# A change to a kernel

A Trainium2 kernel in Tile. Each change is traced through the code before it is run; then its result is given, and at the end why.

## The reference

~~~python
import numpy as np
def setup_inputs():
    B, S, D = (16, 2048, 1024)
    return {'x': np.random.randn(B, S, D).astype(np.float32), 'w': np.random.randn(D, D).astype(np.float32), 'decay': (0.9 * np.random.rand(D) + 0.05).astype(np.float32)}
def reference(x, w, decay):
    B, S, D = x.shape
    xw = x @ w
    out = np.zeros_like(xw)
    out[:, 0, :] = xw[:, 0, :].copy()
    for t in range(1, S):
        out[:, t, :] = decay[None, :] * out[:, t - 1, :] + xw[:, t, :]
    return out.astype(np.float32)
import numpy as _np_drawn
_drawn = setup_inputs
def setup_inputs():
    _np_drawn.random.seed(47498954)
    return _drawn()
~~~

## The kernel

This version passes the check below.

~~~python
import dataclasses
from contextlib import ExitStack
import concourse.bass as bass
import concourse.tile as tile
from concourse import mybir
from concourse._compat import with_exitstack
from concourse.masks import make_identity
FP32 = mybir.dt.float32
BF16 = mybir.dt.bfloat16
ALU = mybir.AluOpType
def _ap(ap_obj: bass.AP, new_ap, extra_offset=0):
    return dataclasses.replace(
        ap_obj,
        ap=[list(p) for p in new_ap],
        offset=ap_obj.offset + extra_offset,
    )
@with_exitstack
def kernel_body(
    ctx: ExitStack,
    tc: tile.TileContext,
    x: bass.AP,
    w: bass.AP,
    decay: bass.AP,
    out: bass.AP,
):
    nc = tc.nc
    pin = tc.keep_in_program_order
    B, S, D = x.shape
    assert w.shape == (D, D)
    NQ = 4
    P = 32
    CQ = D // NQ
    K = CQ // P
    M = K // 2
    TL = 512
    NJ = TL // P
    NC = S // TL
    R = K // 2
    CH = D // 2
    CR = CH // NQ
    const = ctx.enter_context(tc.tile_pool(name="const", bufs=1))
    sb = ctx.enter_context(tc.tile_pool(name="sb", bufs=1))
    psp = ctx.enter_context(tc.tile_pool(name="psp", bufs=1, space=bass.MemoryType.PSUM))
    turns = {}
    def ring(pool, name, count, shape, dtype=FP32):
        i = turns[name] = turns.get(name, -1) + 1
        return pool.tile(shape, dtype, name=f"{name}{i % count}")
    def quad(q):
        return slice(q * P, (q + 1) * P)
    chunks = [(b, c * TL) for b in range(B) for c in range(NC)]
    nch = len(chunks)
    groups = [[c, c + 1] for c in range(0, nch, 2)]
    for g in groups:
        assert chunks[g[0]][0] == chunks[g[1]][0]
    dec = const.tile([128, K], FP32, name="dec")
    dec2 = psp.tile([128, 512], FP32, name="dec2")
    wsb = const.tile([128, K, K, NQ, P], BF16, name="wsb")
    wcols = wsb.rearrange("p k (h r) q i -> p k h q r i", h=2)
    def ot_tile(nj):
        return ring(sb, "ot", 4, [128, nj, CR])
    xb_of = {}
    xw_of = {}
    xt_of = {}
    def load(c, q, j0=0, j1=NJ):
        b, t0 = chunks[c]
        if c not in xb_of:
            xb_of[c] = ring(sb, "xb", 3, [128, NJ, CQ], BF16)
        pin(nc.gpsimd.dma_start(
            out=xb_of[c][quad(q), j0:j1],
            in_=_ap(x, [[D, P], [P * D, j1 - j0], [1, CQ]],
                    (b * S + t0 + j0 * P) * D + q * CQ)))
    def turn(c, j0=0, j1=NJ):
        if c not in xw_of:
            xw_of[c] = ring(sb, "xw", 2, [128, M, NJ, P, 2], BF16)
        src = xb_of[c][:, j0:j1].rearrange("p j c -> p (j c)").bitcast(FP32)
        dst = xw_of[c].rearrange("p m j i e -> p (m j i e)").bitcast(FP32)
        pin(nc.vector.transpose(
            out=dst.rearrange("p (m j i) -> p j m i", m=M, i=P)[:, j0:j1],
            in_=src.rearrange("p (j m c) -> p j m c", m=M, c=P)))
    def part(c, copy, m0, m1, j0=0, j1=NJ):
        if c not in xt_of:
            xt_of[c] = ring(sb, "xt", 5, [128, M, 2, TL], BF16)
        src = xw_of[c][:, m0:m1, j0:j1].rearrange("p m j i e -> p m e (j i)")
        pin(copy(out=xt_of[c][:, m0:m1, :, j0 * P:j1 * P], in_=src))
    def matmul(ps, n, k, xt, t0=0, t1=TL, start=0):
        pin(nc.tensor.matmul(
            out=ps[:, t0:t1],
            lhsT=wsb[:, k, n].rearrange("p q i -> p (q i)"),
            rhs=xt[:, k // 2, k % 2, t0:t1],
            start=(k == 0 and t0 == start),
            stop=(k == K - 1),
        ))
    last = {}
    class Tile:
        def __init__(self, g, n, ps, ot):
            self.b, self.t0 = chunks[g[0]]
            self.T = TL * len(g)
            self.n, self.ps, self.ot = n, ps, ot
            self.final = g == [nch - 1]
            if len(g) == 2:
                self.paired = n % R != R - 1
            else:
                self.paired = n % 2 == 0 and not (self.final and n == K - 2)
            self.so = ring(sb, "so", 4, [128, 2 * TL + 2])
            self.prev = None if self.t0 == 0 else last[n]
            if self.t0 + self.T < S:
                last[n] = const.tile([128, 1], FP32, name=f"keep{n}", bufs=2)
                self.keep = last[n]
            else:
                self.keep = None
        def decayed(self, src):
            h = ring(sb, "h", 4, [128, TL])[:, 0:self.T // 2]
            pin(nc.scalar.activation(
                out=h, in_=src, func=mybir.ActivationFunctionType.Copy,
                scale=dec[:, self.n:self.n + 1]))
            return h
        def pair(self):
            if not self.paired:
                return
            T = self.T
            self.xs = ring(sb, "xs", 3, [128, 2 * TL])[:, 0:T]
            pin(nc.scalar.copy(out=self.xs, in_=self.ps))
            g = self.decayed(self.ps[:, 0:T:2])
            if self.prev is None:
                pin(nc.gpsimd.memset(self.so[:, 1:2], 0.0))
            else:
                pin(nc.scalar.copy(out=self.so[:, 1:2], in_=self.prev))
            pin(nc.gpsimd.tensor_tensor(
                out=self.xs[:, 1:T:2], in0=g, in1=self.xs[:, 1:T:2], op=ALU.add))
        def scan(self):
            T, n, so = self.T, self.n, self.so
            if self.paired:
                pin(nc.vector.tensor_tensor_scan(
                    out=so[:, 3:T + 2:2],
                    data0=dec2[:, n:n + 1].to_broadcast([128, T // 2]),
                    data1=self.xs[:, 1:T:2],
                    initial=0.0 if self.prev is None else self.prev,
                    op0=ALU.mult,
                    op1=ALU.add,
                ))
            else:
                parts = self.ps if isinstance(self.ps, tuple) else (self.ps,)
                size = T // len(parts)
                before = 0.0 if self.prev is None else self.prev
                for i, ps in enumerate(parts):
                    t = 2 + i * size
                    pin(nc.vector.tensor_tensor_scan(
                        out=so[:, t:t + size],
                        data0=dec[:, n:n + 1].to_broadcast([128, size]),
                        data1=ps,
                        initial=before,
                        op0=ALU.mult,
                        op1=ALU.add,
                    ))
                    before = so[:, t + size - 1:t + size]
        def complete(self):
            T, so = self.T, self.so
            if self.paired:
                h = self.decayed(so[:, 1:T + 1:2])
                pin(nc.gpsimd.tensor_tensor(
                    out=so[:, 2:T + 2:2], in0=h, in1=self.xs[:, 0:T:2], op=ALU.add))
            if self.keep is not None:
                pin(nc.scalar.copy(out=self.keep, in_=so[:, T + 1:T + 2]))
        def back(self):
            T, n = self.T, self.n
            pin(nc.vector.transpose(
                out=self.ot[:, :, n % R * P:(n % R + 1) * P],
                in_=self.so[:, 2:T + 2].rearrange("p (i t) -> p i t", t=P)))
            if self.final:
                if n % 2:
                    self.store(n - 1, n + 1)
            elif n % R == R - 1:
                self.store(n + 1 - R, n + 1)
        def store(self, n0, n1):
            c0 = n0 % R * P
            size = (n1 - n0) * P
            for q in (0, 2, 1, 3):
                pin(nc.sync.dma_start(
                    out=_ap(out, [[D, P], [P * D, self.T // P], [1, size]],
                            (self.b * S + self.t0) * D + n0 // R * CH + q * CR + c0),
                    in_=self.ot[quad(q), :, c0:c0 + size]))
    room = [ot_tile(2 * NJ).rearrange("p j c -> p (j c)") for _ in range(2)]
    size = M * CH
    stage = {(0, 0): room[0][:, 0:size],
             (0, 1): room[0][:, size:size * 3 // 2].bitcast(BF16),
             (1, 0): room[1][:, 0:size // 2].bitcast(BF16),
             (1, 1): room[1][:, size // 2:size].bitcast(BF16)}
    def load_w(queue, h, e):
        for q in range(NQ):
            pin(queue.dma_start(
                out=stage[h, e][quad(q)].rearrange("p (m d) -> p m d", m=M),
                in_=_ap(w, [[2 * D, P], [2 * P * D, M], [1, CH]],
                        (q * CQ + e) * D + h * CH)))
    def settle(h, e, m, copy):
        src = stage[h, e][:, m * CH:(m + 1) * CH]
        pin(copy(out=wcols[:, 2 * m + e, h],
                 in_=src.rearrange("p (q r i) -> p q r i", q=NQ, r=R)))
    idle = const.tile([128, TL], BF16, name="idle")
    spare = ring(psp, "spare", 1, [128, TL])
    rows = const.tile([128, 2, P], FP32, name="rows")
    pin(nc.vector.memset(idle, 0.0))
    pin(nc.vector.memset(rows, 0.0))
    for _ in range(34):
        pin(nc.tensor.matmul(out=spare, lhsT=idle[:, 0:128], rhs=idle, start=True, stop=True))
    H = NJ // 2
    halves = ((0, H), (H, NJ))
    load_w(nc.sync, 0, 0)
    for q in range(NQ):
        pin(nc.sync.dma_start(
            out=rows[q * P:q * P + R],
            in_=_ap(decay, [[P, R], [CH, 2], [1, P]], q * CR)))
    for j0, j1 in halves:
        for q in range(NQ):
            load(0, q, j0, j1)
    load_w(nc.gpsimd, 0, 1)
    for j0, j1 in halves:
        for q in range(NQ):
            load(1, q, j0, j1)
    load_w(nc.gpsimd, 1, 0)
    load_w(nc.gpsimd, 1, 1)
    for q in range(NQ):
        load(2, q)
    def enter(c, j0, j1):
        turn(c, j0, j1)
        part(c, nc.vector.tensor_copy, 0, 2, j0, j1)
        part(c, nc.scalar.copy, 2, M, j0, j1)
    for e in range(2):
        for m in range(M):
            settle(0, e, m, nc.vector.tensor_copy if m < M // 2 else nc.scalar.copy)
        if e == 0:
            for j0, j1 in halves:
                enter(0, j0, j1)
    cols = const.tile([128, 2, P], FP32, name="cols")
    pin(nc.vector.transpose(out=cols, in_=rows))
    pin(nc.vector.tensor_copy(
        out=dec.rearrange("p (h r) -> p h r", h=2), in_=cols[:, :, 0:R]))
    pin(nc.vector.tensor_tensor(out=dec2[:, 0:K], in0=dec, in1=dec, op=ALU.mult))
    for j0, j1 in halves:
        enter(1, j0, j1)
    for m in range(M):
        settle(1, 0, m, nc.vector.tensor_copy)
    agenda = {}
    loads = []
    def at(step, f, *args):
        agenda.setdefault(step, []).append(lambda: f(*args))
    def turn_and_load(c):
        turn(c)
        if 2 <= c < nch - 3:
            loads.extend((c + 3, q) for q in range(NQ))
    for m in range(M):
        at(0, settle, 1, 1, m, nc.vector.tensor_copy)
    steps = {2: (3, 3, 4), 3: (4, 5, 5), 4: (7, 8, 10)}
    for gi, g in enumerate(groups):
        for l, c in enumerate(g):
            if c > 1:
                ahead = (-7, -6, -4) if l else (-11, -10, -8)
                when = steps.get(c, [gi * K + s for s in ahead])
                at(when[0], turn_and_load, c)
                at(when[1], part, c, nc.scalar.copy, 0, 2)
                at(when[2], part, c, nc.scalar.copy, 2, M)
    waiting = []
    def behind(new):
        if new is not None:
            new.pair()
        before = waiting[-1] if waiting else None
        if before is not None and before.paired:
            before.scan()
        if new is not None and not new.paired:
            new.scan()
        if before is not None:
            before.complete()
        waiting.append(new)
        if len(waiting) == 4:
            waiting.pop(0)
        for tl, lag in ((waiting[0] if len(waiting) == 3 else None, True),
                        (before, False)):
            if tl is not None and tl.paired == lag:
                tl.back()
    loads.extend((c, q) for c in (3, 4) for q in range(NQ))
    slots = [(g, n) for g in groups[:-1] for n in range(K)]
    slots += [(groups[-1], n) for n in range(R)]
    slots += [([c], n) for c in groups[-1] for n in range(R, K)]
    for step, (g, n) in enumerate(slots):
        T = TL * len(g)
        if n % R == 0:
            ot = ot_tile(NJ * len(g))
        if step == 0:
            heads = [ring(psp, "ps", 3, [128, T]) for _ in range(3)]
            firsts = [ps[:, 0:TL] for ps in heads] + [spare]
            for j0, j1 in halves:
                for k in range(0, K, 2):
                    for i in range(R):
                        matmul(firsts[i], i, k, xt_of[0], j0 * P, j1 * P)
            for k in range(1, K, 2):
                for i in range(R):
                    matmul(firsts[i], i, k, xt_of[0])
            for j0, j1 in halves:
                for i in range(2):
                    for k in range(K):
                        matmul(heads[i][:, TL:T], i, k, xt_of[1], j0 * P, j1 * P, j0 * P)
        if step < R:
            if n < 3:
                ps, second = heads[n], heads[n][:, TL:T]
            else:
                second = ring(psp, "ps", 3, [128, TL])
                ps = (spare, second)
            if n >= 2:
                for k in range(K):
                    matmul(second, n, k, xt_of[1])
        else:
            if len(g) == 2 or n % R < 3:
                ps = ring(psp, "ps", 3, [128, T])
            else:
                ps = ring(psp, "spare", 1, [128, TL])
            for k in range(K):
                for l, c in enumerate(g):
                    matmul(ps[:, l * TL:(l + 1) * TL], n, k, xt_of[c])
        behind(Tile(g, n, ps, ot))
        for f in agenda.pop(step, []):
            f()
        for _ in range(2 if len(loads) > NQ else 1):
            if loads:
                load(*loads.pop(0))
    behind(None)
    behind(None)
    assert not agenda and not loads
_INS = ['x', 'w', 'decay']
_OUTS = [((16, 2048, 1024), 'float32')]
def kernel(**inputs):
    import numpy as _np
    import concourse.bacc as _bacc
    import concourse.tile as _tile
    from concourse import mybir as _mybir
    from concourse.bass_utils import run_bass_kernel_spmd as _run
    nc = _bacc.Bacc("TRN2", target_bir_lowering=False, num_devices=1)
    arrays, args = {}, []
    for name in _INS:
        a = _np.ascontiguousarray(inputs[name])
        if a.dtype.kind in "iu":
            a = a.astype(_np.int64)
        arrays[f"in_{name}_dram"] = a
        args.append(nc.dram_tensor(f"in_{name}_dram", a.shape, _mybir.dt.from_np(a.dtype), kind="ExternalInput").ap())
    for i, (shape, dtype) in enumerate(_OUTS):
        dt = _mybir.dt.from_np(_np.dtype(dtype))
        args.append(nc.dram_tensor(f"out_{i}_dram", shape, dt, kind="ExternalOutput").ap())
    with _tile.TileContext(nc) as tc:
        kernel_body(tc, *args)
    r = _run(nc, [arrays], core_ids=[0])
    got = tuple(r.results[0][f"out_{i}_dram"] for i in range(len(_OUTS)))
    return got[0]
~~~

## The check

Each version is built for the chip and then run in the instruction-level simulator with its race detector on. The run must end, and the outputs must be finite and agree with the reference within bounds. A version can fail by a data race, a semaphore race, a deadlock, NaN or inf, wrong values, a read of memory that it has not written, or a refusal by the build. The simulator fills memory that was never written with NaN and refuses most reads of bytes that still belong to an earlier tile. Tile gives a tile its slot at its first write; tiles of one tag take their slots in the order in which the code first writes them, while other ready work may be reordered; a deadlock over slots is found when the kernel is built. The race detector takes semaphore waits and drains, with what follows from them, as order. Queue order serves between TensorE's matmuls and transposes, except in the row-tile case below; on another engine it does not order a compute instruction's write after an earlier compute instruction's read, whatever the distance. It also counts as data races, when nothing orders them, two engines on one PSUM bank and 32-partition quadrant, reads included; two matmuls from different row tiles of one tiling mode into one bank and quadrant; and two Pool instructions in which different Q7 cores both read or both write the same 16 partitions, the cores being counted from each operand's start partition. A wait on an engine's compute instruction covers its earlier compute instructions. Most reads of SBUF or PSUM bytes last written under another tensor's name are refused, padding included.

## Change 1, to the kernel above

~~~diff
--- before.py
+++ after.py
@@ -92,15 +92,14 @@
         ))
     last = {}
     class Tile:
-        def __init__(self, g, n, ps, ot):
+        def __init__(self, g, n, ps, ot, there):
             self.b, self.t0 = chunks[g[0]]
             self.T = TL * len(g)
-            self.n, self.ps, self.ot = n, ps, ot
+            self.n, self.ps, self.ot, self.there = n, ps, ot, there
             self.final = g == [nch - 1]
-            if len(g) == 2:
-                self.paired = n % R != R - 1
-            else:
-                self.paired = n % 2 == 0 and not (self.final and n == K - 2)
+            self.paired = n % R != R - 1 and not (self.final and n == K - 2)
+            if len(tiles) in direct or len(tiles) - len(slots) in direct:
+                self.paired = False
             self.so = ring(sb, "so", 4, [128, 2 * TL + 2])
             self.prev = None if self.t0 == 0 else last[n]
             if self.t0 + self.T < S:
@@ -166,11 +165,11 @@
             pin(nc.vector.transpose(
                 out=self.ot[:, :, n % R * P:(n % R + 1) * P],
                 in_=self.so[:, 2:T + 2].rearrange("p (i t) -> p i t", t=P)))
-            if self.final:
-                if n % 2:
-                    self.store(n - 1, n + 1)
-            elif n % R == R - 1:
-                self.store(n + 1 - R, n + 1)
+            self.there.add(n)
+            size = 2 if self.final else R
+            n0 = n // size * size
+            if self.there.issuperset(range(n0, n0 + size)):
+                self.store(n0, n0 + size)
         def store(self, n0, n1):
             c0 = n0 % R * P
             size = (n1 - n0) * P
@@ -181,18 +180,20 @@
                     in_=self.ot[quad(q), :, c0:c0 + size]))
     room = [ot_tile(2 * NJ).rearrange("p j c -> p (j c)") for _ in range(2)]
     size = M * CH
-    stage = {(0, 0): room[0][:, 0:size],
-             (0, 1): room[0][:, size:size * 3 // 2].bitcast(BF16),
-             (1, 0): room[1][:, 0:size // 2].bitcast(BF16),
-             (1, 1): room[1][:, size // 2:size].bitcast(BF16)}
-    def load_w(queue, h, e):
+    stage = {(0, 0, 0): room[0][:, 0:size // 2],
+             (0, 0, M // 2): room[0][:, size // 2:size * 3 // 4].bitcast(BF16),
+             (0, 1, 0): room[0][:, size:size * 3 // 2].bitcast(BF16),
+             (1, 0, 0): room[1][:, 0:size // 2].bitcast(BF16),
+             (1, 1, 0): room[1][:, size // 2:size].bitcast(BF16)}
+    def load_w(queue, h, e, m0=0, m1=M):
         for q in range(NQ):
             pin(queue.dma_start(
-                out=stage[h, e][quad(q)].rearrange("p (m d) -> p m d", m=M),
-                in_=_ap(w, [[2 * D, P], [2 * P * D, M], [1, CH]],
-                        (q * CQ + e) * D + h * CH)))
+                out=stage[h, e, m0][quad(q)].rearrange("p (m d) -> p m d", m=m1 - m0),
+                in_=_ap(w, [[2 * D, P], [2 * P * D, m1 - m0], [1, CH]],
+                        (q * CQ + m0 * 2 * P + e) * D + h * CH)))
     def settle(h, e, m, copy):
-        src = stage[h, e][:, m * CH:(m + 1) * CH]
+        m0 = M // 2 if (h, e) == (0, 0) and m >= M // 2 else 0
+        src = stage[h, e, m0][:, (m - m0) * CH:(m - m0 + 1) * CH]
         pin(copy(out=wcols[:, 2 * m + e, h],
                  in_=src.rearrange("p (q r i) -> p q r i", q=NQ, r=R)))
     idle = const.tile([128, TL], BF16, name="idle")
@@ -204,7 +205,7 @@
         pin(nc.tensor.matmul(out=spare, lhsT=idle[:, 0:128], rhs=idle, start=True, stop=True))
     H = NJ // 2
     halves = ((0, H), (H, NJ))
-    load_w(nc.sync, 0, 0)
+    load_w(nc.sync, 0, 0, 0, M // 2)
     for q in range(NQ):
         pin(nc.sync.dma_start(
             out=rows[q * P:q * P + R],
@@ -212,6 +213,7 @@
     for j0, j1 in halves:
         for q in range(NQ):
             load(0, q, j0, j1)
+    load_w(nc.gpsimd, 0, 0, M // 2, M)
     load_w(nc.gpsimd, 0, 1)
     for j0, j1 in halves:
         for q in range(NQ):
@@ -224,12 +226,13 @@
         turn(c, j0, j1)
         part(c, nc.vector.tensor_copy, 0, 2, j0, j1)
         part(c, nc.scalar.copy, 2, M, j0, j1)
+    for m in range(2):
+        settle(0, 0, m, (nc.vector.tensor_copy, nc.scalar.copy)[m])
+    for j0, j1 in halves:
+        enter(0, j0, j1)
     for e in range(2):
-        for m in range(M):
-            settle(0, e, m, nc.vector.tensor_copy if m < M // 2 else nc.scalar.copy)
-        if e == 0:
-            for j0, j1 in halves:
-                enter(0, j0, j1)
+        for m in range(0 if e else 2, M):
+            settle(0, e, m, (nc.vector.tensor_copy, nc.scalar.copy)[m % 2])
     cols = const.tile([128, 2, P], FP32, name="cols")
     pin(nc.vector.transpose(out=cols, in_=rows))
     pin(nc.vector.tensor_copy(
@@ -239,51 +242,64 @@
         enter(1, j0, j1)
     for m in range(M):
         settle(1, 0, m, nc.vector.tensor_copy)
-    agenda = {}
-    loads = []
-    def at(step, f, *args):
-        agenda.setdefault(step, []).append(lambda: f(*args))
+    slots = [(g, n) for g in groups[:-1] for n in range(K)]
+    slots += [([c], n) for c in groups[-1] for n in range(K)]
+    tiles = []
     def turn_and_load(c):
         turn(c)
         if 2 <= c < nch - 3:
             loads.extend((c + 3, q) for q in range(NQ))
-    for m in range(M):
-        at(0, settle, 1, 1, m, nc.vector.tensor_copy)
-    steps = {2: (3, 3, 4), 3: (4, 5, 5), 4: (7, 8, 10)}
-    for gi, g in enumerate(groups):
-        for l, c in enumerate(g):
-            if c > 1:
-                ahead = (-7, -6, -4) if l else (-11, -10, -8)
-                when = steps.get(c, [gi * K + s for s in ahead])
-                at(when[0], turn_and_load, c)
-                at(when[1], part, c, nc.scalar.copy, 0, 2)
-                at(when[2], part, c, nc.scalar.copy, 2, M)
-    waiting = []
-    def behind(new):
-        if new is not None:
-            new.pair()
-        before = waiting[-1] if waiting else None
-        if before is not None and before.paired:
-            before.scan()
-        if new is not None and not new.paired:
-            new.scan()
-        if before is not None:
-            before.complete()
-        waiting.append(new)
-        if len(waiting) == 4:
-            waiting.pop(0)
-        for tl, lag in ((waiting[0] if len(waiting) == 3 else None, True),
-                        (before, False)):
-            if tl is not None and tl.paired == lag:
-                tl.back()
-    loads.extend((c, q) for c in (3, 4) for q in range(NQ))
-    slots = [(g, n) for g in groups[:-1] for n in range(K)]
-    slots += [(groups[-1], n) for n in range(R)]
-    slots += [([c], n) for c in groups[-1] for n in range(R, K)]
+    loads = [(c, q) for c in (3, 4) for q in range(NQ)]
+    deeds = {
+        "P": lambda s: tiles[s % len(slots)].pair(),
+        "S": lambda s: tiles[s % len(slots)].scan(),
+        "C": lambda s: tiles[s % len(slots)].complete(),
+        "B": lambda s: tiles[s % len(slots)].back(),
+        "T": turn_and_load,
+        "X": lambda c: part(c, nc.scalar.copy, 0, 2),
+        "Y": lambda c: part(c, nc.scalar.copy, 2, M),
+        "x": lambda c: part(c, nc.vector.tensor_copy, 0, 2),
+        "y": lambda c: part(c, nc.vector.tensor_copy, 2, M),
+        "W": lambda m: settle(1, 1, m, nc.vector.tensor_copy),
+        "w": lambda m: settle(1, 1, m, nc.scalar.copy),
+        "L": lambda i: load(*loads.pop(0)) if loads else None,
+    }
+    agenda = {
+        0: "P0 W0 W1 W2 W3 L L",
+        1: "P1 S0 L L",
+        2: "P2 S1 C0 L L",
+        3: "S2 S3 C1 C2 B0 B1 B3 L L",
+        4: "P4 C3 T2 X2 Y2 B2 L",
+        5: "P5 S4 C4 T3 X3 L",
+        6: "P6 S5 C5 Y3 B4 L",
+        7: "S6 S7 C6 B5 L",
+        8: "P8 C7 T4 X4 B6 B7 L",
+        -1: "S-1 C-2 B-2 C-1 B-1",
+    }
+    direct = ()
+    later = {10: ["Y4"]}
+    for c in range(5, nch):
+        first = c // 2 * K
+        ahead = (7, 6, 4) if c % 2 else (11, 10, 8)
+        for letter, a in zip("TXY", ahead):
+            later.setdefault(first - a, []).append(f"{letter}{c}")
+    def usual(s):
+        paired = [t.paired for t in tiles]
+        do = [f"P{s}"] if paired[s] else []
+        if paired[s - 1]:
+            do.append(f"S{s - 1}")
+        if not paired[s]:
+            do.append(f"S{s}")
+        do.append(f"C{s - 1}")
+        if paired[s - 2]:
+            do.append(f"B{s - 2}")
+        if not paired[s - 1]:
+            do.append(f"B{s - 1}")
+        return do + later.get(s, []) + ["L"] * (2 if len(loads) > NQ else 1)
     for step, (g, n) in enumerate(slots):
         T = TL * len(g)
         if n % R == 0:
-            ot = ot_tile(NJ * len(g))
+            ot, there = ot_tile(NJ * len(g)), set()
         if step == 0:
             heads = [ring(psp, "ps", 3, [128, T]) for _ in range(3)]
             firsts = [ps[:, 0:TL] for ps in heads] + [spare]
@@ -315,15 +331,11 @@
             for k in range(K):
                 for l, c in enumerate(g):
                     matmul(ps[:, l * TL:(l + 1) * TL], n, k, xt_of[c])
-        behind(Tile(g, n, ps, ot))
-        for f in agenda.pop(step, []):
-            f()
-        for _ in range(2 if len(loads) > NQ else 1):
-            if loads:
-                load(*loads.pop(0))
-    behind(None)
-    behind(None)
-    assert not agenda and not loads
+        tiles.append(Tile(g, n, ps, ot, there))
+        do = agenda.get(step, agenda.get(step - len(slots)))
+        for deed in usual(step) if do is None else do.split():
+            deeds[deed[0]](int(deed[1:] or 0))
+    assert not loads
 _INS = ['x', 'w', 'decay']
 _OUTS = [((16, 2048, 1024), 'float32')]
 def kernel(**inputs):
~~~

### Trace

1. The diff in order.
 - `Tile.__init__` gains `there`. `paired` becomes `n % R != R - 1` except final n=6, and `direct` can switch it off.
 - `back` adds n to `there` and stores only when a whole range is present (2 wide if final, otherwise R).
 - `stage[(0,0)]` splits into an fp32 half and a bf16 half, and `load_w`/`settle` take m0.
 - The second half of w(0,0) now loads on the gpsimd queue.
 - `settle` and `enter` are reordered, and `settle` alternates between vector and scalar.
 - `slots` now has both chunks of the last group single for all n.
 - `behind`, `at` and the agenda are replaced by a string table `deeds`/`agenda`, plus `usual(s)` and `later`.
 - The two trailing `behind(None)` calls go, and key -1 replaces them.

2. Staging sizes. `ot_tile(2*NJ)` has 32*128 = 4096 fp32 columns and size = 2048.
 - (0,0,0) is columns 0:1024 fp32, which is m=0,1 at 512 each.
 - (0,0,2) is columns 1024:1536 as bf16, 1024 elements, m=2,3. (0,1,0) is columns 2048:3072 as bf16, 2048 elements. Nothing overlaps.
 - The source row for m0=2 is q*256 + 128 + e, as the `2*P*m` stride requires.
 - The cast runs on gpsimd, where the Trainium skill's DMA page places casts; the fp32 half stays on sync. `settle` for m=2 reads offset 0 of the second piece. Names and bytes agree.

3. Is any weight read before `settle`? m=0,1 of (0,0) precede `enter(0)`. The later loop covers m=2,3 of e=0 and m=0..3 of e=1. (1,0) follows, and `W0..W3` come at step 0. Matmuls with n>=4 start at step 4. All weights are written first.

4. Loads and the xb ring (3).
 - Steps 0 to 3 pop all eight entries for chunks 3 and 4, whose slots 0 and 1 were turned in the prologue.
 - T2 at step 4 appends chunk 5 and one L follows. T3 at 5 appends chunk 6, and T4 at 8 appends chunk 7.
 - Pops by step 7 number four after the first eight, so chunk 5 is loaded before T5 at 16-7=9. By step 12 thirteen have popped, so chunks 6 and 7 are in before T6 at 13.
 - An entry for c+3 exists only after `turn(c)`, so no load is queued ahead of its slot's last read. T60 falls at 229 and appends chunk 63, and T63 is at 241. `assert not loads` holds.

5. xw (2) and xt (5).
 - T4 at 8 reuses the slot of chunk 2, whose Y is at 4. T5 at 9 reuses chunk 3's, with Y3 at 6. T6 at 13 follows Y4 at 10.
 - X5 at 10 takes the xt slot of chunk 0, last used by matmuls at step 7. X7 at 18 takes chunk 2's, last used at 15. X9 at 26 takes chunk 4's, last used at 23.
 - Step 8 needs chunks 2 and 3: Y2 is at 4, Y3 at 6. No cycle and no stale read.

6. Start-up tiles by hand.
 - S0 at 1, C0 at 2, B0 at 3; S1 at 2, C1 and B1 at 3; S2 and C2 at 3, B2 at 4.
 - S3 and B3 fall at 3, C3 at 4. Tile 3 is unpaired, so `complete` only copies keep and B3 may precede it.
 - 4: S5, C5, B6. 5: S6, C6, B7. 6: S7, C7, B8. 7: S7, C8, B8, where the figures are steps.
 - At step 9, `usual` gives P9 S8 C8 and no B7, which is already done. Each back is called once so far.
 - The store of tiles 0..3 fires at B2, when `there` is complete.

7. Could the so ring (4) or ps ring (3) deadlock? P4 needs B0 (step 3), P6 needs B2 (step 4), P8 needs B4 (step 6), S11 needs B7 (step 8). Each ps tile is read by P in its own step, or by S in its own step when unpaired, before the third later allocation. For the pieces at step 3, P0 precedes the reuse of ps0. Banks: 3*2 + spare + dec2 = 8. These orders are issue orders of pinned code with Tile's waits behind them, and they close the question.

8. A middle trip. At s=100 (n=4), `usual` gives P100, no S99 (n=3 is unpaired, scanned at 99), C99, B98, B99. This equals the old `behind`.

9. The tail. `slots` holds 248 + 16 = 264 entries. Steps 256..263 are chunk 63, n=0..7, with `final` true.
 - Pairing: n=4 (260) paired, n=5 (261) paired since 5%4=1, n=6 (262) and n=7 (263) unpaired.
 - Step 261: P261 S260 C260, and B259, which is unpaired.
 - Step 262 (`usual`): S261 S262 C261, B260 through `paired[s - 2]`, and no B261 because `paired[s - 1]` is true.
 - Step 263: `agenda.get(263, agenda.get(-1))` gives "S-1 C-2 B-2 C-1 B-1", that is S263 C262 B262 C263 B263.

10. Who calls B261? `usual(263)` would have, through `paired[s - 2]`, but key -1 replaces it. The string has no B-3, and nothing runs after the loop because the trailing `behind(None)` calls are gone. `direct = ()` leaves tile 261 paired, so the `not paired[s - 1]` branch at 262 does not save it. The back of tile 261 is never issued.

11. Consequence. For final tiles `size = 2`, so n=4,5 form one range with n0=4. B260 adds 4 to `there`, but 5 never joins. B262 and B263 test range(6,8) only. `store(4, 6)` is therefore never called. For batch 15, t = 1536..2047, columns 512 + q*128 + 0..63 for each q receive no DMA. Those DRAM bytes of `out` are never written, and under the stated rule memory never written holds NaN.

12. Does something fail sooner? `store(6, 8)` reads columns 64:128 of the ot tile, written by B262 and B263. Columns 0:64 are not read on chip, so no read is refused. Keep for chunk 62 is written at C and read as `prev` at the matching n of chunk 63, eight steps later. No build refusal or race has appeared.

13. Forecast. The staging, rings and banks close. The missing back of slot 261 is certain on every schedule. It shows as an output block left unwritten, with NaN in the output the likely form; finite wrong values would follow only if that DRAM started as zeros.

Verdict before the run: it produces NaN or inf (chance of passing: 3 in 100).

### Result

The version produced NaN or inf.

~~~text
output 0 (16, 2048, 1024): relative error nan (under 2e-2 is asked for); farthest at (15, 1536, 512): nan for 18.356725692749023; 131072 of 33554432 elements are not finite
~~~

## Trying a fix

Steps 10 and 11 found it: key -1 never calls the back of slot 261. The farthest element (15, 1536, 512) starts the block that `store(4, 6)` owes, and 131072 is its 512 times by 4 quadrants of 64 columns. Adding `B-3` there restores `usual`'s order.

~~~diff
--- before.py
+++ after.py
@@ -275,5 +275,5 @@
         7: "S6 S7 C6 B5 L",
         8: "P8 C7 T4 X4 B6 B7 L",
-        -1: "S-1 C-2 B-2 C-1 B-1",
+        -1: "S-1 C-2 B-3 B-2 C-1 B-1",
     }
     direct = ()
~~~

`B-3` resolves to tile 261, whose scan and complete ran at step 262. It adds n=5 to the set that already holds 4, so `store(4, 6)` is issued once, and B263 still triggers `store(6, 8)`. No tile or slot is added, so space and ring turns stay as they are. The remaining risk is a finite error that the NaN hid, which the table's other rows do not suggest. Chance of passing: 95 in 100.

The patched version passed the check.

The patched version passed, so with B261 issued no finite error had been hidden behind the NaN; the patched version was not run on a chip. The patch cures the fault: the missing back is issued and its block stored. It adds no wait beyond those of that deed and gives up no part of the change. Leaving step 263 to `usual` does not suffice alone, since B263 has to follow it.

## Why change 1 failed

The rule comes from the code: a block reaches `out` only if every tile of its range has its `back` issued, as only `back` adds n to `there` and it stores only when `self.there.issuperset(range(n0, n0 + size))`.

In the first kernel final n=5 was unpaired, and two `behind(None)` calls drained the queue.

A chip would be harmed too: no DMA writes those output bytes, whatever they hold beforehand.

The trace in hindsight. The forecast was right. Step 10 decided it ("The string has no B-3"), and the patched version, which adds only that deed, passed.

Step 9 is false in "Step 261: P261 S260 C260, and B259". B259 is issued at step 260 through `not paired[s - 1]`; step 261 issues no back, as 259 is unpaired and 260 is paired.

Step 12 is loose in "eight steps later": C248 runs at step 249, P256 first reads the kept value at step 256, seven steps on, and S256 reads it again at 257, eight steps on. Neither point touches the cause.

The first result settles step 13's doubt: the unwritten DRAM showed as NaN, not zeros. That step's "only if that DRAM started as zeros" is too narrow: any finite values held there could have shown as finite wrong values. It also shows no build refusal or earlier stop.

To carry over. When a draining pipeline is replaced by a hand-written schedule with a general fallback, list each deed for the last few tiles under the new pairing rule, and check that every tile's final deed appears, since the store of its range fires only when all of them have been issued.
